# Transformer layer with two attention branches, gates, norms and feed-forward

A Trainium2 kernel in Tile, and a series of changes to it. Each change is traced through the code, then its result is given.

The kernel computes one layer for 512 tokens: two attention branches (`unit_a` and `unit_b`), gates, an output projection, layer norms and a feed-forward part. Operands are split into high and low `F32R` parts, so that a few PE matmuls accumulate a near-fp32 product in PSUM; ACT and DVE evacuate, mask, exponentiate and normalise, POOL moves small statistics, and SP loads weights. Every step is registered through `Program.op` with read and write tokens, and an op depends, apart from the ops named in `after`, only on earlier ops that used exactly the same tokens. Most SBUF tiles come from one slab tag of 77 slots and PSUM tiles from eight banks, both divided into classes. The word list `ORDER` fixes the sequence in which projections, turns and attention units are registered.

## The inputs

The reference program's inputs, by name, type and shape:

~~~text
x: float32 [1, 512, 1024]
w_in: float32 [1, 1024, 3840]
a_sink: float32 [1, 16]
w_gate: float32 [1, 1024, 2048]
b_gate: float32 [1, 2048]
w_br_a: float32 [1, 1024, 1024]
w_br_b: float32 [1, 256, 1024]
w_out: float32 [1, 1024, 1024]
ln1_g: float32 [1, 1024]
ln1_b: float32 [1, 1024]
w_ff_gate: float32 [1, 1024, 2816]
w_ff_up: float32 [1, 1024, 2816]
w_ff_down: float32 [1, 2816, 1024]
ln2_g: float32 [1, 1024]
ln2_b: float32 [1, 1024]
~~~

## The kernel

This version passes the check below. Parts that the changes do not touch are left out, as marked.

~~~python
import heapq
from collections import deque
from contextlib import ExitStack
import concourse.bass as bass
import concourse.tile as tile
from concourse import mybir
from concourse._compat import with_exitstack
F32 = mybir.dt.float32
F32R = mybir.dt.float32r
BF16 = mybir.dt.bfloat16
AF = mybir.ActivationFunctionType
ALU = mybir.AluOpType
P = 128
S = 512
D = 1024
KD = D // P
DFF = 2816
NFF = DFF // P
NR = 4
ALPHA = 2.0 ** 0.25
LN_EPS = 1e-5
BIG = 3.0e38
U_KA = 0
U_QA = U_KA + 2
U_VA = U_QA + 8
U_QKB = U_VA + 2
U_V0 = U_QKB + 12
U_VB = U_V0 + 2
U_GATE = U_VB + 4
U_BRA = U_GATE + 16
U_BRB = U_BRA + 8
U_OUT = U_BRB + 2
U_FF = U_OUT + 8
U_DOWN = U_FF + 2 * NFF
N_UNITS = U_DOWN + NFF
PE, ACT, DVE, POOL, SP = "PE", "ACT", "DVE", "POOL", "SP"
HOP, HOP_PE, SAME = 0.20, 0.33, 0.11
BIAS = 0.2
SPARE, SPARE2 = 18, 8
BRANCHES = "a0 a1 a2 b0 a3 b1 b2 a4 b3 b4 a5 b5 b6 a6 b7 a7"
N_BEGIN = 2
N_HALF = 3
N_LAST1, N_LAST = 5, 4
BANKS = dict(dense=3, s=2, tb=2, o=1, d=8)
UNITS = 2
SPIN = 4
CUTS = ((0, 128), (128, 256), (256, 512))
FIRST = {("k", 0): (-1000, -998.2, -997.2), ("q", 0): (-998.8, -998.1, -997.1), ("v", 0): (-998.7, -998, -997),
         ("k", 1): (-996.9,), ("q", 1): (-996.7,), ("v", 1): (-996.6,),
         "x": (-999.9, -998.5, -997.5, -996.95, -996.8, -996.5, -996.4, -996.3)}
N_WS, N_WHL, N_ATT, N_WHL1, N_TWO = 6, 16, 16, 40, 4
N_CHUNK, N_PAIR, N_WF, N_WS2, N_WHL2 = 3, 3, 9, 9, 20
STEPS = {6 * c + f: [(c, n) for n in ns] for c in range(3)
         for f, ns in ((6, (0, 1)), (7, (2,)), (8, (3,)), (9, (4,)), (10, (5,)), (11, (6,))) if 6 * c + f < 22}
STEPS[21] = [(2, 4), (2, 5), (2, 6)]
ORDER = """
VA q1 T G q2 A0 q3 q4 G k1 T G A1 q5 G q6 q7 T A2 G G A3 G
Q00 K00 T V Q01 K01 T Q02 K02 T V0 B0 B1 g2 Q10 K10 T Q11 K11 T Q12 K12 T B2 B3 g7
"""
class Buf:
    def __init__(self, kind, cls, make):
        self.keys, self.make = (kind,) + (cls if isinstance(cls, tuple) else (cls,)), make
        self.tile = None
        self.users = 0
        self.end = 0.0
    @property
    def t(self):
        return self.tile
class Op:
    __slots__ = ("alts", "fn", "prio", "left", "ready", "succ", "bufs", "new", "done", "eng", "strict", "moves", "urgent")
class Program:
    def __init__(self, limits):
        self.limits = limits
        self.used = {k: 0 for k in limits}
        self.ops = []
        self.writer, self.readers = {}, {}
        self.T = 0.0
        self.spare = SPARE
        self.strict = False
        self.urgent = False
    @staticmethod
    def buf_of(tok):
        return tok[0] if isinstance(tok, tuple) else tok
    def op(self, alts, fn, reads=(), writes=(), prio=0.0, after=(), abs_prio=None, moves=0.0):
        o = Op()
        o.urgent = self.urgent
        o.alts, o.fn = alts, fn
        o.prio = (self.T + prio if abs_prio is None else abs_prio, len(self.ops))
        o.ready, o.done, o.eng = 0.0, None, None
        deps = set(a for a in after if a is not None)
        for t in reads:
            deps.update(self.writer.get(t, ()))
        for t in writes:
            deps.update(self.writer.get(t, ()))
            deps.update(self.readers.get(t, ()))
        deps.discard(o)
        for t in reads:
            self.readers.setdefault(t, []).append(o)
        for t in writes:
            self.writer[t] = [o]
            self.readers[t] = []
        o.bufs, o.new = [], []
        o.strict, o.moves = self.strict, moves
        for t in list(reads) + list(writes):
            b = self.buf_of(t)
            if b not in o.bufs:
                o.bufs.append(b)
                b.users += 1
        o.succ = []
        o.left = len(deps)
        for d in deps:
            d.succ.append(o)
        self.ops.append(o)
        return o
# ... lines 115 to 137 left out
    def run(self):
# ... lines 139 to 143 left out
        dma = [0.0, 0.0]
        def add(o):
            heapq.heappush(times, o.ready)
            for e, _ in o.alts:
                pending[e].append(o)
# ... lines 149 to 233 left out
    def stuck(self, pending):
        raise RuntimeError("no operation can go on: " + str(self.used) + str(
            {e: [(o.prio, [b.keys for b in o.bufs if b.tile is None]) for o in v[:6]]
             for e, v in pending.items()}))
def act(n, psum=False, extra=0):
    return (0.052 if psum else 0.094) + 0.000833 * n + 0.093 * extra
def dve(n, fast=False, extra=0.0):
    return 0.069 + (0.00074 if fast else 0.00104) * n + extra
def pe(n):
    return max(0.11, 0.0133 + n / 2400)
@with_exitstack
def hybrid_layer(ctx: ExitStack, tc: tile.TileContext, wpack, xT, xtok, sink, bgate,
# ... lines 246 to 248 left out
    slab = ctx.enter_context(tc.tile_pool(name="slab", bufs=1))
    dram = ctx.enter_context(tc.tile_pool(name="dram", bufs=1, space=bass.MemoryType.DRAM))
    psum = ctx.enter_context(tc.tile_pool(name="psum", bufs=8, space=bass.MemoryType.PSUM))
    N_SLOT = 85 - 2 * N_TWO
# ... lines 253 to 258 left out
    def name(s):
        cnt[0] += 1
        return f"{s}{cnt[0]}"
    def slot(dt=F32, cls=None):
        cls = cls or "gen"
        return Buf("slot", cls, lambda: slab.tile([P, S], dt, tag="slab", bufs=N_SLOT, name=name("sl")))
    def bank(cls):
        return Buf("bank", cls, lambda: psum.tile([P, S], F32, tag="bank", bufs=8, name=name("ps")))
    def two(dt=F32R):
        return Buf("two", None, lambda: slab.tile([P, 2, S], dt, tag="two", bufs=N_TWO, name=name("tw")))
    def x4():
        return Buf("x4", None, lambda: slab.tile([P, 4, S], F32R, tag="x4", bufs=4, name=name("x4")))
    def stats():
        return Buf("st", None, lambda: slab.tile([P, 96], F32, tag="st", bufs=4, name=name("st")))
    def fixed(shape, nm):
        b = Buf("fixed", None, None)
        b.tile = slab.tile(shape, F32, tag=nm, bufs=1, name=nm)
        return b
    def copy(eng, dst, src):
        if eng == ACT:
            nc.scalar.activation(dst, src, AF.Copy)
        else:
            nc.vector.tensor_copy(dst, src)
    def f32(ap):
        return ap.bitcast(F32)
    def load(b, src, cost=0.73, prio=0.0, abs_prio=None, dst=None, after=()):
        return op([(SP, cost)], lambda e: nc.sync.dma_start(dst() if dst else b.t, src), writes=[b],
                  prio=prio, abs_prio=abs_prio, after=after)
    def cp_alts(n, ps=False):
        return [(ACT, act(n, ps)), (DVE, dve(n, not ps))]
    def cp64():
        return [(ACT, act(S, extra=1.3)), (DVE, 0.45)]
    def split(src, h, l, prio=0.0, abs_prio=None, hold=()):
        op(cp_alts(S), lambda e: copy(e, h.t, src.t), reads=[src], writes=[h, *hold], prio=prio,
           abs_prio=abs_prio)
        op([(DVE, dve(S))], lambda e: nc.vector.tensor_tensor(l.t, src.t, f32(h.t), op=ALU.subtract),
           reads=[src, h], writes=[l], prio=prio, abs_prio=abs_prio)
    LOOK, LOOK_E, LOOK_W, LOOK_U, LOOK_T = 130.0, 80.0, 30.0, 15.0, (-300.0, -118.0, -114.5, -108.0)
    def half_unit(u, j, look=LOOK):
        st, h, l = slot(F32, "ws"), slot(F32R, "whl"), slot(F32R, "whl")
        load(st, wpack[u, :, j * S:(j + 1) * S], prio=-look)
        split(st, h, l, prio=-look, hold=[(l, "room")])
        return h, l
# ... lines 302 to 320 left out
    def wtok(b, c):
        for c0, c1 in pieces.get(b, ()):
            if c0 <= c < c1:
                return (b, c0)
        return b
    def unit(u, look=LOOK):
        return [half_unit(u, 0, look), half_unit(u, 1, look)]
# ... lines 328 to 331 left out
    warm = slab.tile([P, S], BF16, tag="warm", bufs=1, name="warm")
# ... lines 333 to 336 left out
    def spin(e):
        for i in range(2):
            mm(wps.t, warm[:, :P], warm, start=True, stop=True)
# ... lines 340 to 344 left out
    def xtok_of(k):
        return [(xh4[k // 4], k % 4), (xl4[k // 4], k % 4)]
# ... lines 347 to 368 left out
    op([(DVE, 0.06)], lambda e: nc.vector.memset(eps.t, LN_EPS), writes=[eps], abs_prio=-2000)
    def feat_k(ps, wu, k, mov, toks, nk=KD, col=None, n0=0, n1=S):
        j, c = col(k) if col else (k // 4, (k % 4) * P)
        wh, wl = wu[j]
        mh, ml = mov[0][k], mov[1][k]
        def go(e):
            a, b = wh.t[:, c:c + P], wl.t[:, c:c + P]
            x0, x1 = mh()[:, n0:n1], ml()[:, n0:n1]
            o = ps.t[:, n0:n1]
            mm(o, a, x0, start=(k == 0), stop=False)
            mm(o, a, x1, start=False, stop=False)
            mm(o, b, x0, start=False, stop=(k == nk - 1))
        op([(PE, 3 * pe(n1 - n0))], go, reads=[wtok(wh, c), wtok(wl, c), *toks(k)], writes=[ps])
        pr.T += 3 * pe(n1 - n0)
    XM = (xh, xl)
    def feat_x(ps, wu):
        for k in range(KD):
            feat_k(ps, wu, k, XM, xtok_of)
    EV, NOW = -100.0, -300.0
    SHUF = [*range(8, 16), *range(0, 8), *range(24, 32), *range(16, 24)]
    class Turn:
        def __init__(self):
            self.m, self.t = [], slot()
        def add(self, ps, post, *args):
            raw, n = slot(), len(self.m)
            op(cp_alts(S, True), lambda e: copy(e, raw.t, ps.t), reads=[ps], writes=[raw], prio=EV)
            for hh in range(2):
                op([(SP, 0.1)], lambda e, a=64 * hh, d=32 * n + 16 * hh: nc.sync.dma_start(
                    self.t.t[d:d + 16], raw.t[a:a + 16]), reads=[raw], writes=[(self.t, n, hh)], prio=EV)
            heads = [tuple(slot(F32R) for _ in range(2 - (post is q_post))) for _ in range(2)]
            self.m.append((raw, heads, post, args))
            return [post.head(h, hh, *args) for hh, h in enumerate(heads)]
        def turn(self):
            n = len(self.m)
            t, w = self.t, slot()
            r = slice(0, 32 * n)
            toks = [(t, i, hh) for i in range(n) for hh in range(2)]
            op([(DVE, dve(S, extra=0.03))], lambda e: nc.vector.stream_shuffle(w.t[r], t.t[r], SHUF), reads=toks,
               writes=[w], prio=EV)
            op([(DVE, dve(S))], lambda e: nc.vector.tensor_tensor(t.t[r], t.t[r], cosT.t[r], op=ALU.mult),
               reads=[*toks, *[(cosT, i) for i in range(8)]], writes=[t], prio=EV)
            op([(DVE, dve(S))], lambda e: nc.vector.tensor_tensor(w.t[r], w.t[r], sinT.t[r], op=ALU.mult),
               reads=[w, *[(sinT, i) for i in range(8)]], writes=[w], prio=EV)
            op([(DVE, dve(S))], lambda e: nc.vector.tensor_tensor(t.t[r], t.t[r], w.t[r], op=ALU.add),
               reads=[t, w], writes=[t], prio=EV)
            for i, (raw, heads, post, args) in enumerate(self.m):
                for hh in range(2):
                    op([(SP, 0.1)], lambda e, raw=raw, a=64 * hh, d=32 * i + 16 * hh: nc.sync.dma_start(
                        raw.t[a:a + 16], t.t[d:d + 16]), reads=[t, raw], writes=[(raw, hh)], prio=EV)
                post(raw, heads, *args)
    def view(ap, nt, src):
        if nt == 0:
            return ap
        if src:
            return ap.rearrange("p (r t i) -> p t r i", r=4, t=nt)
        return ap.rearrange("p (t r i) -> p t r i", r=4, t=nt)
    def q_post(R, heads, nt, kv_half):
        for hh in range(2):
            a = 64 * hh
# ... lines 428 to 437 left out
    q_post.head = lambda h, hh, nt, kv_half: (h[0], 64 * kv_half[hh])
    def k_post(R, heads, nt):
        for hh in range(2):
            a, c = 64 * hh, 64 - 64 * hh
            t, kl = heads[hh]
            for d, key in ((a, "h"), (c, "d")):
                op(cp64(), lambda e, t=t, a=a, d=d: copy(
                    e, view(t.t[d:d + 64], nt, False), view(R.t[a:a + 64], nt, True)),
                   reads=[R, (R, hh)], writes=[(t, key), (kl, "room" + key)], prio=EV)
            op([(DVE, dve(S, extra=0.11))], lambda e, t=t, kl=kl, a=a: nc.vector.tensor_tensor(
                view(kl.t[a:a + 64], nt, False), view(R.t[a:a + 64], nt, True),
                view(f32(t.t[a:a + 64]), nt, False), op=ALU.subtract),
               reads=[R, (R, hh), (t, "h")], writes=[(kl, "h")], prio=EV)
            op(cp64(), lambda e, kl=kl, a=a, c=c: copy(e, kl.t[c:c + 64], f32(kl.t[a:a + 64])),
               reads=[(kl, "h")], writes=[(kl, "d")], prio=EV)
    k_post.head = lambda h, hh, nt: h
    def k_sides(R, heads):
        for hh in range(2):
            a, c = 64 * hh, 64 - 64 * hh
            for i, t in enumerate(heads[hh]):
                src = lambda i=i, a=a: R.t[a:a + 64, 256 * i:256 * i + 256].rearrange("p (r c) -> p r c", r=2)
                at = lambda d, x, t=t: t.t[d:d + 64].rearrange("p (r x c) -> p r x c", r=2, x=2)[:, :, x]
                for d, key in ((a, "h"), (c, "d")):
                    op([(ACT, act(256, extra=1.3)), (DVE, 0.26)], lambda e, d=d, src=src, at=at: copy(e, at(d, 0), src()),
                       reads=[R, (R, hh)], writes=[(t, key)], prio=EV)
                op([(DVE, dve(256, extra=0.08))], lambda e, src=src, at=at, a=a: nc.vector.tensor_tensor(
                    at(a, 1), src(), f32(at(a, 0)), op=ALU.subtract), reads=[R, (R, hh), (t, "h")],
                   writes=[(t, "l")], prio=EV)
                op([(ACT, act(256, extra=1.3)), (DVE, 0.26)], lambda e, at=at, a=a, c=c: copy(
                    e, at(c, 1), f32(at(a, 1))), reads=[(t, "l")], writes=[(t, "m")], prio=EV)
    k_sides.head = lambda h, hh: h
    def scores(o_of, q, qc, k, kc, n):
        (qt, hr), (kt, kl) = q, k
        def go():
            o = o_of()
            mm(o, qt.t[:, qc:qc + P], kt.t[:, kc:kc + n], start=True, stop=False, skip_group_check=True)
            mm(o, qt.t[:, qc:qc + P], kl.t[:, kc:kc + n], start=False, stop=True, skip_group_check=True)
        return go, [(qt, "h"), (qt, "l"), (kt, "h"), (kt, "d"), (kl, "h"), (kl, "d")]
    def turned_values(u, nt, turn_by=0, done=None):
        src = []
        w = S // nt
        for i in range(2):
            ps = done
            if i or not done:
                ps = bank("dense")
                feat_x(ps, unit(u + i))
            t = slot()
            def evac(e, t=t, ps=ps):
                s = view(ps.t, nt, True)
                if turn_by:
                    copy(e, view(t.t[:, turn_by * w:], nt - turn_by, False), s[:, :nt - turn_by])
                    copy(e, view(t.t[:, :turn_by * w], turn_by, False), s[:, nt - turn_by:])
                else:
                    copy(e, view(t.t, nt, False), s)
            op(cp_alts(S, True), evac, reads=[ps], writes=[t], prio=EV)
            src.append(t)
        res = []
        for b in range(NR):
            pb = bank("tb")
            def turn(e, pb=pb, b=b):
                for i in range(2):
                    nc.tensor.transpose(pb.t[:, i * P:(i + 1) * P], src[i].t[:, b * P:(b + 1) * P], ident.t)
            op([(PE, 0.22)], turn, reads=[*src, ident], writes=[pb])
            res.append(value_split(pb))
        return res
    def value_split(pb, c0=0):
        t = slot(F32R)
        v = lambda: t.t.rearrange("p (h c) -> p h c", h=4)
# ... lines 506 to 511 left out
        return t
    def vtok(t):
        return [(t, "h"), (t, "l")]
    def token_values():
# ... lines 516 to 524 left out
        for r in range(NR):
            ps = bank("dense")
            for k in range(KD):
                wh, wl = parts_[k]
                def go(e, ps=ps, k=k, wh=wh, wl=wl, r=r):
                    a, b = xh[k]()[:, r * P:(r + 1) * P], xl[k]()[:, r * P:(r + 1) * P]
                    mm(ps.t, a, wh.t, start=(k == 0), stop=False)
                    mm(ps.t, a, wl.t, start=False, stop=False)
                    mm(ps.t, b, wh.t, start=False, stop=(k == KD - 1))
# ... lines 534 to 538 left out
    exps, lasts = [], []
    def normalise(p_of, tok, n, f_of, ftok):
        def go(e):
            if e == ACT:
                nc.scalar.activation(p_of(), p_of(), AF.Copy, scale=f_of())
            else:
                nc.vector.tensor_scalar(p_of(), p_of(), f_of(), None, op0=ALU.mult)
        op([(ACT, act(n, extra=1)), (DVE, dve(n, True))], go, reads=[tok, ftok], writes=[tok])
    def turned_probs(srcs, toks):
        pb = bank("tb")
        def go(e):
            for i, s in enumerate(srcs):
                nc.tensor.transpose(pb.t[:, i * P:(i + 1) * P], s(), ident.t)
        op([(PE, 0.37)], go, reads=[*toks, ident], writes=[pb])
        h, l = slot(F32R, "att"), slot(F32R, "att")
        op(cp_alts(S, True), lambda e: copy(e, h.t, pb.t), reads=[pb], writes=[h, (l, "room")])
        op([(DVE, dve(S))], lambda e: nc.vector.tensor_tensor(l.t, pb.t, f32(h.t), op=ALU.subtract),
           reads=[pb, h], writes=[l])
        return h, l
    oa2 = [two(F32) for _ in range(4)]
    obT = [slot(F32, "res") for _ in range(2)]
    def unit_a(g, b, qs, kk, vs):
        kbs = [t for t in (b - 1, b, b + 1) if 0 <= t < NR]
        n = len(kbs) * P
        m0 = (kbs[0] - b + 1) * P
        U = Buf("unit", None, lambda: True)
        st = stats()
        ps_ = []
        for h in range(4):
            sb, p = bank("s"), slot(F32, "att")
            ps_.append(p)
            go, toks = scores(lambda sb=sb: sb.t[:, :n], qs[h], b * P, kk, kbs[0] * P, n)
            op([(PE, 2 * pe(n))], lambda e, go=go: go(), reads=toks + ([(U, 0)] if h else []),
               writes=[sb] + ([] if h else [(U, 0)]))
            c = 4 * g + h
            op([(POOL, 0.13)], lambda e, p=p, c=c: nc.gpsimd.tensor_copy(p.t[:, n:n + 1], nsink.t[:, c:c + 1]),
               reads=[nsink, (U, 0)], writes=[(p, "s")])
            op([(DVE, dve(n, extra=0.06))], lambda e, p=p, sb=sb, c=c, h=h: nc.vector.tensor_tensor_reduce(
                out=p.t[:, :n], in0=sb.t[:, :n], in1=mA.t[:, m0:m0 + n], scale=-0.125,
                scalar=nsink.t[:, c:c + 1], op0=ALU.add, op1=ALU.min, accum_out=st.t[:, h:h + 1]),
               reads=[sb, mA, nsink, (p, "s")], writes=[p, (st, "m", h)])
            exps.append(op([(ACT, act(n + 1, extra=2))], lambda e, p=p, h=h: nc.scalar.activation(
                p.t[:, :n + 1], p.t[:, :n + 1], AF.Exp, bias=st.t[:, h:h + 1], scale=-1.0,
                accum_out=st.t[:, 4 + h:5 + h]), reads=[p, (st, "m", h)], writes=[p, (st, "l", h)]))
        op([(DVE, 0.12)], lambda e: nc.vector.reciprocal(st.t[:, 8:12], st.t[:, 4:8]),
           reads=[(st, "l", h) for h in range(4)], writes=[(st, "r")])
        for h in range(4):
            normalise(lambda h=h: ps_[h].t[:, :n], ps_[h], n, lambda h=h: st.t[:, 8 + h:9 + h], (st, "r"))
        o = bank("o")
        for j, kb in enumerate(kbs):
            hh, ll = turned_probs([lambda h=h, j=j: ps_[h].t[:, j * P:(j + 1) * P] for h in range(4)], ps_)
            def pv(e, j=j, kb=kb, hh=hh, ll=ll):
                v = vs[kb].t.rearrange("p (h c) -> p h c", h=4)[:, g, :]
                mm(o.t, v, hh.t, start=(j == 0), stop=False)
                mm(o.t, v, ll.t, start=False, stop=(j == len(kbs) - 1))
            op([(PE, 2 * pe(S))], pv, reads=[hh, ll, *vtok(vs[kb])], writes=[o])
        t = slot(F32, "att")
        op(cp_alts(S, True), lambda e: copy(e, t.t[0:64], o.t[64:128]), reads=[o], writes=[t])
        def add(e):
            for a in range(2):
                dst = oa2[g].t[64 * a:64 * a + 64].rearrange("p m (r t i) -> p m r t i", r=4, t=4)[:, :, :, b]
                x, y = [v[0:64].rearrange("p (m a r i) -> p m a r i", m=2, a=2, r=4)[:, :, a] for v in (o.t, t.t)]
                nc.vector.tensor_tensor(dst, x, y, op=ALU.add)
        lasts.append(op([(DVE, 0.67)], add, reads=[o, t, (U, 0)], writes=[(oa2[g], b)]))
    def unit_b(hs, q, k, v0, v1, v2):
        U = Buf("unit", None, lambda: True)
        st = stats()
        pn = [slot(F32, "att"), slot(F32, "att")]
        pd = [slot(F32, "att"), slot(F32, "att")]
        win = [(64, 256), (0, 256), (0, 256), (0, 192)]
        def zero(e):
            nc.gpsimd.memset(pn[0].t[:, 0:64], 0.0)
            nc.gpsimd.memset(pn[1].t[:, 448:512], 0.0)
        op([(POOL, 0.3)], zero, reads=[(q[2][0], "l"), (k[2][1], "m")], writes=[(pn[0], "z"), (pn[1], "z"), (U, 0)])
        for half in range(2):
            sb = bank("s")
            gos, toks = [], []
            for b in (2 * half, 2 * half + 1):
                w0, w1 = win[b]
                c = (b % 2) * 256
                go, tk = scores(lambda sb=sb, c=c, w0=w0, w1=w1: sb.t[:, c + w0:c + w1],
                                q[0], b * P, k[0], b * P - 64 + w0, w1 - w0)
                gos.append(go)
                toks += tk
            op([(PE, 4 * pe(256))], lambda e, gos=gos: [g() for g in gos], reads=toks + [(U, 0)], writes=[sb])
            for b in (2 * half, 2 * half + 1):
                w0, w1 = win[b]
                c = (b % 2) * 256
                op([(DVE, dve(256, extra=0.06))], lambda e, sb=sb, b=b, c=c, w0=w0, w1=w1, half=half:
                   nc.vector.tensor_tensor_reduce(
                       out=pn[half].t[:, c + w0:c + w1], in0=sb.t[:, c + w0:c + w1], in1=mB.t[:, w0:w1],
                       scale=-0.125, scalar=BIG, op0=ALU.add, op1=ALU.min, accum_out=st.t[:, b:b + 1]),
                   reads=[sb, mB, (pn[half], "z")], writes=[(pn[half], b), (st, "m", b)])
                exps.append(op([(ACT, act(256, extra=2))], lambda e, b=b, c=c, w0=w0, w1=w1, half=half:
                            nc.scalar.activation(
                                pn[half].t[:, c + w0:c + w1], pn[half].t[:, c + w0:c + w1], AF.Exp,
                                bias=st.t[:, b:b + 1], scale=-1.0, accum_out=st.t[:, 16 + b:17 + b]),
                    reads=[(pn[half], b), (st, "m", b)], writes=[(pn[half], b), (st, "l", b)]))
        for half in range(2):
            for r in (2 * half, 2 * half + 1):
                c = (r % 2) * 256
                sb = bank("s")
                def go(e, sb=sb, r=r, c=c):
                    for g in (1, 2):
                        mm(sb.t.rearrange("p (x g c) -> p x g c", x=2, g=2)[:, :, g - 1],
                           q[g][0].t[:, r * P:(r + 1) * P],
                           k[g][r // 2].t[:, c:c + 256].rearrange("p (x c) -> p x c", x=2),
                           start=True, stop=True, skip_group_check=True)
                toks = [(q[g][0], w) for g in (1, 2) for w in "hl"] + [(k[g][r // 2], w) for g in (1, 2) for w in "hdlm"]
                op([(PE, 2 * pe(256))], go, reads=toks + [(U, 0)], writes=[sb])
                op([(DVE, dve(256))], lambda e, sb=sb, c=c, half=half: nc.vector.tensor_tensor(
                    pd[half].t[:, c:c + 256], sb.t[:, 0:256], mB.t[:, 256:512], op=ALU.add), reads=[sb, mB],
                   writes=[(pd[half], r)])
                op([(DVE, dve(256, extra=0.06))], lambda e, sb=sb, r=r, c=c, half=half:
                   nc.vector.tensor_tensor_reduce(
                       out=pd[half].t[:, c:c + 256], in0=sb.t[:, 256:512], in1=pd[half].t[:, c:c + 256],
                       scale=-0.125, scalar=BIG, op0=ALU.add, op1=ALU.min, accum_out=st.t[:, 4 + r:5 + r]),
                   reads=[sb, (pd[half], r)], writes=[(pd[half], r), (st, "m", 4 + r)])
                exps.append(op([(ACT, act(256, extra=2))], lambda e, r=r, c=c, half=half: nc.scalar.activation(
                    pd[half].t[:, c:c + 256], pd[half].t[:, c:c + 256], AF.Exp, bias=st.t[:, 4 + r:5 + r],
                    scale=-1.0, accum_out=st.t[:, 20 + r:21 + r]),
                    reads=[(pd[half], r), (st, "m", 4 + r)], writes=[(pd[half], r), (st, "l", 4 + r)]))
        for r in range(NR):
            def cross(e, r=r):
                for b in range(NR):
                    x, y = slice(32 * b, 32 * b + 32), slice(32 * r, 32 * r + 32)
                    nc.gpsimd.tensor_copy(st.t[x, 12 + r:29 + r:16], st.t[y, b:17 + b:16])
                    nc.gpsimd.tensor_copy(st.t[y, 8 + b:25 + b:16], st.t[x, 4 + r:21 + r:16])
            op([(POOL, 2.07)], cross, reads=[(st, w, i) for w in "ml" for i in range(8)],
               writes=[(st, "x", r)])
        def merge1(e):
            t = st.t
            nc.vector.tensor_tensor(t[:, 32:40], t[:, 0:8], t[:, 8:16], op=ALU.min)
            nc.vector.tensor_tensor(t[:, 40:48], t[:, 32:40], t[:, 0:8], op=ALU.subtract)
            nc.vector.tensor_tensor(t[:, 48:56], t[:, 32:40], t[:, 8:16], op=ALU.subtract)
# ... lines 674 to 682 left out
        op([(DVE, 0.74)], merge2, reads=[(st, "d")], writes=[(st, "f")])
        for b in range(NR):
            half, c = b // 2, (b % 2) * 256
            w0, w1 = win[b]
            normalise(lambda half=half, c=c, w0=w0, w1=w1: pn[half].t[:, c + w0:c + w1], (pn[half], b), 256,
                      lambda b=b: st.t[:, 88 + b:89 + b], (st, "f"))
        for r in range(NR):
            half, c = r // 2, (r % 2) * 256
            normalise(lambda half=half, c=c: pd[half].t[:, c:c + 256], (pd[half], r), 256,
                      lambda r=r: st.t[:, 92 + r:93 + r], (st, "f"))
        o = bank("o")
        for g, vs in ((1, v1), (2, v2)):
            hh, ll = turned_probs(
                [lambda r=r, g=g: pd[r // 2].t[:, (r % 2) * 256 + (g - 1) * P:(r % 2) * 256 + g * P]
                 for r in range(NR)], [(pd[r // 2], r) for r in range(NR)])
            def pv(e, g=g, vs=vs, hh=hh, ll=ll):
                for r in range(NR):
                    v = vs[r].t.rearrange("p (h c) -> p h c", h=4)[:, hs, :]
                    c = slice(r * P, (r + 1) * P)
                    mm(o.t[:, c], v, hh.t[:, c], start=(g == 1 and r == 0), stop=False, skip_group_check=True)
                    mm(o.t[:, c], v, ll.t[:, c], start=False, stop=False, skip_group_check=True)
            op([(PE, 8 * pe(P))], pv, reads=[hh, ll] + [x for t in vs for x in vtok(t)], writes=[o])
        def window(b, low):
            half, c = b // 2, (b % 2) * 256 + (0 if low else P)
            return lambda: pn[half].t[:, c:c + P]
        for ms in ((1, 2), (3, 0)):
            srcs, toks = [], []
            for m in ms:
                prs = [(m - 1, False), (m, True)] if m else [(0, True), (3, False)]
                for b, low in prs:
                    srcs.append(window(b, low))
                    toks += [(pn[b // 2], b), (pn[b // 2], "z")]
            hh, ll = turned_probs(srcs, toks)
            def pv(e, ms=ms, hh=hh, ll=ll):
                for n, m in enumerate(ms):
                    v = v0[m].t.rearrange("p (h c) -> p h c", h=4)[:, hs, :]
                    dst = o.t.rearrange("p (r b i) -> p r b i", r=4, b=4)
                    dst = dst[:, :, m - 1:m + 1] if m else dst[:, :, 0:4:3]
                    for part in (hh, ll):
                        src = part.t[:, n * 256:(n + 1) * 256].rearrange("p (b r i) -> p r b i", b=2, r=4)
                        mm(dst, v, src, start=False, stop=(m == 0 and part is ll), skip_group_check=True)
            op([(PE, 4 * pe(256))], pv, reads=[hh, ll] + [x for m in ms for x in vtok(v0[m])], writes=[o])
        t = slot(F32, "att")
        op(cp_alts(S, True), lambda e: copy(e, t.t[0:64], o.t[64:128]), reads=[o], writes=[t])
        a = 64 * (hs % 2)
        lasts.append(op([(DVE, dve(S))], lambda e: nc.vector.tensor_tensor(
            obT[hs // 2].t[a:a + 64], o.t[0:64], t.t[0:64], op=ALU.add),
            reads=[o, t, (U, 0)], writes=[(obT[hs // 2], hs % 2)]))
    gz = {}
    away = {}
    def gate(f, put=False):
        ps = bank("dense")
        feat_x(ps, unit(U_GATE + f))
        t = slot()
        gz[f] = t
        op([(ACT, act(S, True, 1))], lambda e: nc.scalar.activation(t.t, ps.t, AF.Identity, bias=bg.t[:, f:f + 1]),
           reads=[ps, bg], writes=[t], prio=EV)
        if put:
            d = Buf("dram", None, lambda: dram.tile([P, S], F32, name=name("gz")))
            op([(SP, 0.73)], lambda e: nc.sync.dma_start(d.t, t.t), reads=[t], writes=[d], prio=EV)
            away[f] = d
    def dense(u, *post):
        ps = bank("dense")
        feat_x(ps, unit(u))
        return env["turn"].add(ps, *post)
# ... lines 748 to 755 left out
    def step(w):
# ... lines 757 to 771 left out
        elif w[0] in "gG":
            for _ in range(int(w[1:] or 1)):
                gate(env["gate"], w[0] == "G")
                env["gate"] += 1
        elif w[0] in "QK":
            pair, g = int(w[1]), int(w[2])
            u = U_QKB + 6 * pair + 2 * g + (w[0] == "K")
            if w[0] == "Q":
                env["qs"][pair, g] = dense(u, q_post, 4 if g == 0 else 0, (0, 1))
            else:
                env["ks"][pair, g] = dense(u, k_sides) if g else dense(u, k_post, 8)
        elif w == "V0":
            env["v0"] = turned_values(U_V0, 8, 1)
        elif w == "V":
            env["v1"], env["v2"] = token_values()
        elif w[0] == "B":
            hs = int(w[1])
            unit_b(hs, [env["qs"][hs // 2, g][hs % 2] for g in range(3)],
                   [env["ks"][hs // 2, g][hs % 2] for g in range(3)], env["v0"], env["v1"], env["v2"])
    for w in ORDER.split():
        step(w)
    def free_all(e):
        pr.limits.update(gen=N_SLOT - N_WS2 - N_WHL, ws=N_WS2, whl=N_WHL1)
        pr.spare = SPARE2
# ... lines 796 to 803 left out
    def moving(parts):
        return ([lambda p=p: p[0].t for p in parts], [lambda p=p: p[1].t for p in parts])
# ... lines 806 to 813 left out
    MA = moving(sa)
# ... lines 815 to 841 left out
    for i, w in enumerate(words):
        if "b" in w and not wb:
            sb_ = [split_of(t, [(t, 0), (t, 1)], -20) for t in obT]
            MB = moving(sb_)
# ... lines 846 to 852 left out
    def ln_vectors(gsrc, bsrc, after):
        res = []
        for src in (gsrc, bsrc):
            for j in range(2):
                b = slot()
                load(b, src[j * S:(j + 1) * S].partition_broadcast(P), after=[after], prio=-30)
                res.append(b)
        return res[0:2], res[2:4]
    def tok_major(nk, last, us_of, u0, g, b, finish, fine, alpha=ALPHA):
        acc = {(t, j): bank("d") for t in range(NR) for j in range(2)}
        def kmm(k, t, j, c0, c1, us, wu):
            wh, wl = wu[j]
            ps = acc[t, j]
            def go(e):
                a0, a1 = us[0].t[:, t * P:(t + 1) * P], us[1].t[:, t * P:(t + 1) * P]
                o = ps.t[:, c0:c1]
                mm(o, a0, wh.t[:, c0:c1], start=(k == 0), stop=False, skip_group_check=True)
                mm(o, a0, wl.t[:, c0:c1], start=False, stop=False, skip_group_check=True)
                mm(o, a1, wh.t[:, c0:c1], start=False, stop=(k == nk - 1), skip_group_check=True)
            op([(PE, 3 * pe(c1 - c0))], go, reads=[*us, wh, wl], writes=[ps])
            pr.T += 3 * pe(c1 - c0)
        for k in range(nk - last):
            us = us_of(k)
            wu = unit(u0 + k)
            for t in range(NR):
                for j in range(2):
                    kmm(k, t, j, 0, S, us, wu)
        res = [(k, us_of(k), unit(u0 + k, LOOK if last < nk else LOOK_E)) for k in range(nk - last, nk)]
        for t in range(NR):
            pr.urgent = t == NR - 1
            st = stats()
            pieces = [(0, 0, S), (1, 0, S)]
            toks = []
            for n, (j, c0, c1) in enumerate(pieces):
                ps, z = acc[t, j], xt[t, j]
                for k, us, wu in res:
                    kmm(k, t, j, c0, c1, us, wu)
                toks.append(z)
                w = c1 - c0
                op([(DVE, dve(w))], lambda e, z=z, ps=ps, c0=c0, c1=c1: nc.vector.scalar_tensor_tensor(
                    z.t[:, c0:c1], z.t[:, c0:c1], alpha, ps.t[:, c0:c1], op0=ALU.mult, op1=ALU.add),
                   reads=[z, ps], writes=[z], prio=NOW)
                op([(DVE, dve(w))], lambda e, z=z, st=st, n=n, c0=c0, c1=c1: nc.vector.bn_stats(
                    st.t[:, 6 * n:6 * n + 6], z.t[:, c0:c1]), reads=[z], writes=[(st, n)], prio=NOW)
            np_ = len(pieces)
            op([(DVE, 0.14)], lambda e, st=st, np_=np_: nc.vector.bn_aggr(st.t[:, 32:34], st.t[:, 0:6 * np_]),
               reads=[(st, n) for n in range(np_)], writes=[(st, "a")], prio=NOW)
# ... lines 900 to 920 left out
        pr.urgent = False
    def copy_by_act(dst, src, n, ps, reads, writes, prio=EV):
        op([(ACT, act(n, ps))], lambda e: copy(ACT, dst(), src()), reads=reads, writes=writes, prio=prio)
    h1h4, h1l4 = [x4(), x4()], [x4(), x4()]
    h1f = {(j, n): [slot(), slot()] for j in range(2) for n in range(2)}
    def turn_h1(t, j, c0, c1, tok):
        pb = bank("tb")
        z = xt[t, j]
        def go(e):
            for kk in range(4):
                nc.tensor.transpose(pb.t[:, kk * P:(kk + 1) * P], z.t[:, kk * P:(kk + 1) * P], ident.t)
# ... lines 932 to 934 left out
        def minus(e):
            if e == ACT:
                nc.scalar.activation(h1h4[j].t[:, :, c], src(), AF.Copy, scale=-1.0)
            else:
                nc.vector.tensor_scalar(h1h4[j].t[:, :, c], src(), -1.0, None, op0=ALU.mult)
# ... lines 940 to 954 left out
    HP = S // 2
    LO, HI = slice(0, HP), slice(HP, S)
    su, uf = {}, {}
    silus = {}
    def tt(dst, x, y, o, reads, writes, w=HP, prio=EV):
        op([(DVE, dve(w))], lambda e: nc.vector.tensor_tensor(dst(), x(), y(), op=o), reads=reads, writes=writes,
           prio=prio)
    def parts(h, l, src, reads, n, prio, whole=True):
        copy_by_act(h[0], src, n, False, reads, [h[1], l[2]], prio)
        tt(l[0], src, lambda: f32(h[0]()), ALU.subtract, [*reads, h[1]], [l[1]], n, prio)
    def hl(st, prio):
        h, l = slot(F32R, "whl"), slot(F32R, "whl")
        parts((lambda: h.t, h), (lambda: l.t, l, (l, "room")), lambda: st.t, [st], S, prio)
        return h, l
    TP = {}
# ... lines 970 to 980 left out
    def token_forms():
        def hl2(sts, prio):
            res = []
            for st in sts:
                res.append(hl_in(st, [(st, 0), (st, 1)], prio))
            return res
        b11, b12, b21, b22 = (h1f[0, 0], h1f[0, 1], h1f[1, 0], h1f[1, 1])
        al = lambda st: [(st, 0), (st, 1)]
        def diff(dst, x, y, prio):
            tt(lambda: dst.t, lambda: x.t, lambda: y.t, ALU.subtract, al(x) + al(y), al(dst), S, prio)
        p1, p2, p3, p4 = LOOK_T
# ... lines 992 to 1004 left out
    def tokens_of(kind):
# ... lines 1006 to 1011 left out
        return mk(h1h4), mk(h1l4), [(h[j], t) for h in (h1h4, h1l4) for t in (2 * n, 2 * n + 1)]
    def add_from(dst, u, j, prio):
        return op([(POOL, 1.0)], lambda e: nc.gpsimd.dma_start(
            dst.t, wpack[u, :, j * S:(j + 1) * S], accum_op=ALU.add), reads=[dst], writes=[dst], prio=prio,
            moves=1.5)
    class Quad:
        def __init__(self, f):
            self.f, self.A, self.w = f, {}, {}
# ... lines 1020 to 1022 left out
            def fetch(u, j):
                st = slot(F32, "ws")
                load(st, wpack[u, :, j * S:(j + 1) * S], prio=-LOOK)
                return st
# ... lines 1027 to 1038 left out
        def banks(self, cls):
            self.y, self.xz = bank(cls), bank(cls)
            self.t, self.v = slot(), slot()
        def product(self, s, b, ps, tok, c, first):
            h, l = self.A[s]
            bh, bl, toks = tokens_of(b)
            def go(e, ks=range(4)):
                o = ps.t[:, c]
                for k in ks:
                    wh, wl = h.t[:, k * P:(k + 1) * P], l.t[:, k * P:(k + 1) * P]
                    mm(o, wh, bh[k](), start=(first and k == 0), stop=False, skip_group_check=True)
                    mm(o, wh, bl[k](), start=False, stop=False, skip_group_check=True)
                    mm(o, wl, bh[k](), start=False, stop=(k == 3), skip_group_check=True)
# ... lines 1052 to 1081 left out
    def keep(f, u):
        if f >= 2 * N_PAIR * N_CHUNK:
            su[f] = split_of(u, [(u, 1), (u, 2)])
        else:
            uf[f] = u
    class Chunk:
        STEPS = (("A12", "B21", "x", True, [(0, 0)]), ("A11", "B11", "y", True, [(0, 0)]),
# ... lines 1089 to 1091 left out
        def __init__(self, c):
            self.c, self.pairs = c, range(N_PAIR * c, N_PAIR * (c + 1))
            self.W, self.banks, self.p = {}, {}, {}
        def fetch(self, i, r, j):
            st = Buf("slot", ("gen", "wf"), lambda: slab.tile([P, S], F32, tag="slab", bufs=N_SLOT, name=name("wf")))
            load(st, wpack[U_DOWN + 2 * i + r, :, j * S:(j + 1) * S], prio=-LOOK_W,
                 after=[silus[2 * N_PAIR * self.c + 1]])
            self.W[i, r, j] = st
            return st
# ... lines 1101 to 1148 left out
        def step(self, n):
# ... lines 1150 to 1152 left out
            for a in range(2):
# ... lines 1154 to 1156 left out
                for m in range(N_PAIR):
                    (ah, al, toks), w = forms[m], wh[m]
                    def go(e, ps=ps, ah=ah, al=al, w=w, a=a, m=m):
                        x0, x1 = ah()[:, a * P:(a + 1) * P], al()[:, a * P:(a + 1) * P]
                        mm(ps.t, x0, w[0].t, start=(first and m == 0), stop=False, skip_group_check=True)
                        mm(ps.t, x0, w[1].t, start=False, stop=False, skip_group_check=True)
                        mm(ps.t, x1, w[0].t, start=False, stop=(m == N_PAIR - 1), skip_group_check=True)
# ... lines 1164 to 1176 left out
    STAGES = (("A11", "A12"), ("S1",), ("S2",), ("S3",), ("S4",), ("A22",))
    H = N_HALF
# ... lines 1179 to 1205 left out
    op([(ACT, 1.4)], lambda e: nc.scalar.activation(spare.t, eps.t, AF.Sqrt), reads=[eps], writes=[spare],
       after=[silu])
    def store(t, j, c0, c1, tok):
        op([(SP, 0.73 * (c1 - c0) / S)], lambda e: nc.sync.dma_start(
            out[t, :, j * S + c0:j * S + c1], xt[t, j].t[:, c0:c1]), reads=[tok])
# ... lines 1211 to 1244 left out
    def cols(w, c0):
        return w[:, c0:c0 + 128].reshape(8, 128, 128).transpose(1, 0, 2).reshape(128, 1024)
# ... lines 1247 to 1269 left out
def kernel(x, w_in, a_sink, w_gate, b_gate, w_br_a, w_br_b, w_out, ln1_g, ln1_b,
# ... lines 1271 to 1291 left out
    for name, v in feeds.items():
        v = np.ascontiguousarray(v)
        arrays[name] = v
        args.append(nc.dram_tensor(name, v.shape, mybir.dt.from_np(v.dtype), kind="ExternalInput").ap())
    out = nc.dram_tensor("out", (4, 128, 1024), F32, kind="ExternalOutput").ap()
# ... lines 1297 to 1302 left out
~~~

## The check

Each version is built for the chip and then run in the instruction-level simulator with its race detector on. The run must end, and the outputs must be finite and agree with the reference within bounds. A version can fail by a data race (a PSUM bank conflict among them), a semaphore race, a deadlock, NaN or inf, wrong values, a read of memory that it has not written, or a refusal by the build. The simulator fills memory that was never written with NaN and refuses most reads of bytes that still belong to an earlier tile. Tile gives a tile its slot at its first write; tiles of one tag take their slots in the order in which the code first writes them, while other ready work may be reordered; a deadlock over slots is found when the kernel is built.

## Change 1, to the kernel above

~~~diff
--- before.py
+++ after.py
@@ -43,6 +43,7 @@
 N_LAST1, N_LAST = 5, 4
 BANKS = dict(dense=3, s=2, tb=2, o=1, d=8)
 UNITS = 2
+D_BANK = "s"
 SPIN = 4
 CUTS = ((0, 128), (128, 256), (256, 512))
 FIRST = {("k", 0): (-1000, -998.2, -997.2), ("q", 0): (-998.8, -998.1, -997.1), ("v", 0): (-998.7, -998, -997),
@@ -55,7 +56,7 @@
 STEPS[21] = [(2, 4), (2, 5), (2, 6)]
 ORDER = """
 VA q1 T G q2 A0 q3 q4 G k1 T G A1 q5 G q6 q7 T A2 G G A3 G
-Q00 K00 T V Q01 K01 T Q02 K02 T V0 B0 B1 g2 Q10 K10 T Q11 K11 T Q12 K12 T B2 B3 g7
+Q00 K00 T V Q02 K02 T V0 Q01 K01 T B0 B1 g Q10 K10 T g Q12 K12 T Q11 K11 T B2 B3 g7
 """
 class Buf:
     def __init__(self, kind, cls, make):
@@ -555,6 +556,22 @@
         op([(DVE, dve(S))], lambda e: nc.vector.tensor_tensor(l.t, pb.t, f32(h.t), op=ALU.subtract),
            reads=[pb, h], writes=[l])
         return h, l
+    def turned_sides(srcs, toks):
+        pb = bank("tb")
+        def go(e):
+            for i, s in enumerate(srcs):
+                nc.tensor.transpose(pb.t[:, i * P:(i + 1) * P], s(), ident.t)
+        op([(PE, 0.37)], go, reads=[*toks, ident], writes=[pb])
+        res = []
+        for i in range(2):
+            t = slot(F32R, "att")
+            src = lambda i=i: pb.t[:, 256 * i:256 * i + 256].rearrange("p (r c) -> p r c", r=2)
+            at = lambda j, t=t: t.t.rearrange("p (r x c) -> p r x c", r=2, x=2)[:, :, j]
+            op(cp_alts(256, True), lambda e, src=src, at=at: copy(e, at(0), src()), reads=[pb], writes=[(t, "h")])
+            op([(DVE, dve(256))], lambda e, src=src, at=at: nc.vector.tensor_tensor(
+                at(1), src(), f32(at(0)), op=ALU.subtract), reads=[pb, (t, "h")], writes=[(t, "l")])
+            res.append(t)
+        return res
     oa2 = [two(F32) for _ in range(4)]
     obT = [slot(F32, "res") for _ in range(2)]
     def unit_a(g, b, qs, kk, vs):
@@ -690,18 +707,27 @@
             half, c = r // 2, (r % 2) * 256
             normalise(lambda half=half, c=c: pd[half].t[:, c:c + 256], (pd[half], r), 256,
                       lambda r=r: st.t[:, 92 + r:93 + r], (st, "f"))
-        o = bank("o")
+        o, od = bank("o"), [bank(D_BANK), bank(D_BANK)]
         for g, vs in ((1, v1), (2, v2)):
-            hh, ll = turned_probs(
+            hl_ = turned_sides(
                 [lambda r=r, g=g: pd[r // 2].t[:, (r % 2) * 256 + (g - 1) * P:(r % 2) * 256 + g * P]
                  for r in range(NR)], [(pd[r // 2], r) for r in range(NR)])
-            def pv(e, g=g, vs=vs, hh=hh, ll=ll):
-                for r in range(NR):
-                    v = vs[r].t.rearrange("p (h c) -> p h c", h=4)[:, hs, :]
-                    c = slice(r * P, (r + 1) * P)
-                    mm(o.t[:, c], v, hh.t[:, c], start=(g == 1 and r == 0), stop=False, skip_group_check=True)
-                    mm(o.t[:, c], v, ll.t[:, c], start=False, stop=False, skip_group_check=True)
-            op([(PE, 8 * pe(P))], pv, reads=[hh, ll] + [x for t in vs for x in vtok(t)], writes=[o])
+            for i in range(2):
+                def pv(e, g=g, vs=vs, hl_=hl_, i=i):
+                    for r in (2 * i, 2 * i + 1):
+                        v = vs[r].t.rearrange("p (h c) -> p h c", h=4)[:, hs, :]
+                        c = slice((r % 2) * 256, (r % 2) * 256 + 256)
+                        mm(od[i].t[:, c], v, hl_[i].t[:, c], start=(g == 1 and r % 2 == 0), stop=(g == 2),
+                           skip_group_check=True)
+                op([(PE, 2 * pe(256))], pv, reads=[(hl_[i], "h"), (hl_[i], "l")] + [x for r in (2 * i, 2 * i + 1)
+                                                                             for x in vtok(vs[r])], writes=[od[i]])
+        x = slot(F32, "att")
+        for i in range(2):
+            sides = lambda j, i=i: od[i].t.rearrange("p (r x c) -> p r x c", r=2, x=2)[:, :, j]
+            to = lambda i=i: x.t[:, 256 * i:256 * i + 256].rearrange("p (r c) -> p r c", r=2)
+            op(cp_alts(256, True), lambda e, sides=sides, to=to: copy(e, to(), sides(1)), reads=[od[i]], writes=[(x, i)])
+            op([(DVE, dve(256))], lambda e, sides=sides, to=to: nc.vector.tensor_tensor(
+                to(), to(), sides(0), op=ALU.add), reads=[od[i], (x, i)], writes=[(x, i)])
         def window(b, low):
             half, c = b // 2, (b % 2) * 256 + (0 if low else P)
             return lambda: pn[half].t[:, c:c + P]
~~~

The change reorders the second `ORDER` line and moves the probability-value products of groups 1 and 2 in `unit_b` out of `o` into two `od` banks, summed into `x`. Two things are to be checked: whether the accumulation in `o` is opened by a matmul with `start=True`, and whether the sum held in `x` enters what is written to `obT`.

After the diff the only writers of `o` are the two window ops, with `ms` equal to `(1, 2)` and `(3, 0)`. They issue eight matmuls, and all eight carry `start=False`. The matmuls of groups 1 and 2, which held `start=(g == 1 and r == 0)`, now write `od`. The PSUM tiles that `bank` makes share the eight buffers of tag "bank", so `o` lies where an earlier tile was accumulated or transposed. The Trainium skill's PSUM page states that an opening matmul clears the written-bits, and that a matmul without that flag adds where the bit is set. The matmul for `m` = 1 with `hh` therefore accumulates onto bytes that still belong to the earlier tile, and the simulator refuses that read. A chip would silently add to the stale contents where their bits are set.

`x` receives `od[0]` and `od[1]`, yet no later op reads it: `t` copies `o.t[64:128]`, and `obT` gets `o.t[0:64]` plus `t`. Groups 1 and 2 are lost. This second fault shows only when outputs are compared, while the accumulation into `o` stops the run earlier.

Verdict: it reads memory that it has not written, or goes out of bounds.

Result: the version read memory that it had not written, or went out of bounds.

~~~text
RuntimeError: Attempt to read data for psum tensor ps769_3325 (id: 183) accessed memory that's potentially conflicting with
  - ps729_3066 (line 267, id: 176)
~~~

## Change 2, to the kernel above

~~~diff
--- before.py
+++ after.py
@@ -55,7 +55,7 @@
 STEPS[21] = [(2, 4), (2, 5), (2, 6)]
 ORDER = """
 VA q1 T G q2 A0 q3 q4 G k1 T G A1 q5 G q6 q7 T A2 G G A3 G
-Q00 K00 T V Q01 K01 T Q02 K02 T V0 B0 B1 g2 Q10 K10 T Q11 K11 T Q12 K12 T B2 B3 g7
+Q00 K00 T Q01 K01 T Q02 K02 T V0 V B0 B1 g2 Q10 K10 T Q11 K11 T Q12 K12 T B2 B3 g7
 """
 class Buf:
     def __init__(self, kind, cls, make):
@@ -395,7 +395,7 @@
             for hh in range(2):
                 op([(SP, 0.1)], lambda e, a=64 * hh, d=32 * n + 16 * hh: nc.sync.dma_start(
                     self.t.t[d:d + 16], raw.t[a:a + 16]), reads=[raw], writes=[(self.t, n, hh)], prio=EV)
-            heads = [tuple(slot(F32R) for _ in range(2 - (post is q_post))) for _ in range(2)]
+            heads = [tuple(slot(F32R) for _ in range(1 + (post is k_post))) for _ in range(2)]
             self.m.append((raw, heads, post, args))
             return [post.head(h, hh, *args) for hh, h in enumerate(heads)]
         def turn(self):
@@ -451,21 +451,6 @@
             op(cp64(), lambda e, kl=kl, a=a, c=c: copy(e, kl.t[c:c + 64], f32(kl.t[a:a + 64])),
                reads=[(kl, "h")], writes=[(kl, "d")], prio=EV)
     k_post.head = lambda h, hh, nt: h
-    def k_sides(R, heads):
-        for hh in range(2):
-            a, c = 64 * hh, 64 - 64 * hh
-            for i, t in enumerate(heads[hh]):
-                src = lambda i=i, a=a: R.t[a:a + 64, 256 * i:256 * i + 256].rearrange("p (r c) -> p r c", r=2)
-                at = lambda d, x, t=t: t.t[d:d + 64].rearrange("p (r x c) -> p r x c", r=2, x=2)[:, :, x]
-                for d, key in ((a, "h"), (c, "d")):
-                    op([(ACT, act(256, extra=1.3)), (DVE, 0.26)], lambda e, d=d, src=src, at=at: copy(e, at(d, 0), src()),
-                       reads=[R, (R, hh)], writes=[(t, key)], prio=EV)
-                op([(DVE, dve(256, extra=0.08))], lambda e, src=src, at=at, a=a: nc.vector.tensor_tensor(
-                    at(a, 1), src(), f32(at(a, 0)), op=ALU.subtract), reads=[R, (R, hh), (t, "h")],
-                   writes=[(t, "l")], prio=EV)
-                op([(ACT, act(256, extra=1.3)), (DVE, 0.26)], lambda e, at=at, a=a, c=c: copy(
-                    e, at(c, 1), f32(at(a, 1))), reads=[(t, "l")], writes=[(t, "m")], prio=EV)
-    k_sides.head = lambda h, hh: h
     def scores(o_of, q, qc, k, kc, n):
         (qt, hr), (kt, kl) = q, k
         def go():
@@ -609,7 +594,7 @@
         def zero(e):
             nc.gpsimd.memset(pn[0].t[:, 0:64], 0.0)
             nc.gpsimd.memset(pn[1].t[:, 448:512], 0.0)
-        op([(POOL, 0.3)], zero, reads=[(q[2][0], "l"), (k[2][1], "m")], writes=[(pn[0], "z"), (pn[1], "z"), (U, 0)])
+        op([(POOL, 0.3)], zero, reads=[(q[2][0], "l"), (k[2][1], "d")], writes=[(pn[0], "z"), (pn[1], "z"), (U, 0)])
         for half in range(2):
             sb = bank("s")
             gos, toks = [], []
@@ -779,7 +764,7 @@
             if w[0] == "Q":
                 env["qs"][pair, g] = dense(u, q_post, 4 if g == 0 else 0, (0, 1))
             else:
-                env["ks"][pair, g] = dense(u, k_sides) if g else dense(u, k_post, 8)
+                env["ks"][pair, g] = dense(u, k_post, 8 if g == 0 else 0)
         elif w == "V0":
             env["v0"] = turned_values(U_V0, 8, 1)
         elif w == "V":
~~~

The change removes `k_sides`, prepares the keys of groups 1 and 2 with `k_post`, and places `V` after `V0` in `ORDER`. Two things are to be checked: whether the tokens that `unit_b` names for `k[g]` order its reads after the writes of `k_post`, and whether the slices of `k[g][r // 2]` in its score matmuls match the layout that `k_post` writes.

`k_post` writes `(t, "h")`, `(t, "d")`, `(kl, "h")` and `(kl, "d")`. For `k[g]` equal to `(t, kl)`, `unit_b` reads `(k[g][r // 2], w)` for `w` in "hdlm", so `t` is covered for `r` = 0, 1 and `kl` for `r` = 2, 3. Nobody writes "l" or "m" of these key tiles, and those add no edge. `zero` reads `(k[2][1], "d")`, which the last copy writes. The reads are ordered after the writes.

With `nt` = 0, `k_post` puts the high parts of all 512 keys in `t`, residue `r` at columns `r * P`, and the low parts in `kl` at the same columns. The score matmuls still take `k[g][r // 2].t[:, c:c + 256]` as two sides of 128 columns, and the two DVE ops add both sides. For `r` = 0 these sides are the high keys of residues 0 and 1; for `r` = 1, of residues 2 and 3. For `r` = 2 they are the low parts of residues 0 and 1, and for `r` = 3 of 2 and 3. Every score of groups 1 and 2 sums the wrong keys, so the probabilities and the output are wrong.

Verdict: it gives wrong values.

Result: the version gave wrong values.

~~~text
output 0 (1, 512, 1024): relative error 7.888e-02 (under 2e-2 is asked for); farthest at (0, 141, 1023): 4.703000068664551 for -4.360074996948242
~~~

## Change 3, to the kernel above

~~~diff
--- before.py
+++ after.py
@@ -55,7 +55,7 @@
 STEPS[21] = [(2, 4), (2, 5), (2, 6)]
 ORDER = """
 VA q1 T G q2 A0 q3 q4 G k1 T G A1 q5 G q6 q7 T A2 G G A3 G
-Q00 K00 T V Q01 K01 T Q02 K02 T V0 B0 B1 g2 Q10 K10 T Q11 K11 T Q12 K12 T B2 B3 g7
+Q00 K00 T Q01 K01 T Q02 K02 T V0 V B0 B1 g2 Q10 K10 T Q11 K11 T Q12 K12 T B2 B3 g7
 """
 class Buf:
     def __init__(self, kind, cls, make):
@@ -395,7 +395,7 @@
             for hh in range(2):
                 op([(SP, 0.1)], lambda e, a=64 * hh, d=32 * n + 16 * hh: nc.sync.dma_start(
                     self.t.t[d:d + 16], raw.t[a:a + 16]), reads=[raw], writes=[(self.t, n, hh)], prio=EV)
-            heads = [tuple(slot(F32R) for _ in range(2 - (post is q_post))) for _ in range(2)]
+            heads = [tuple(slot(F32R) for _ in range(1 + (post is k_post))) for _ in range(2)]
             self.m.append((raw, heads, post, args))
             return [post.head(h, hh, *args) for hh, h in enumerate(heads)]
         def turn(self):
@@ -451,21 +451,6 @@
             op(cp64(), lambda e, kl=kl, a=a, c=c: copy(e, kl.t[c:c + 64], f32(kl.t[a:a + 64])),
                reads=[(kl, "h")], writes=[(kl, "d")], prio=EV)
     k_post.head = lambda h, hh, nt: h
-    def k_sides(R, heads):
-        for hh in range(2):
-            a, c = 64 * hh, 64 - 64 * hh
-            for i, t in enumerate(heads[hh]):
-                src = lambda i=i, a=a: R.t[a:a + 64, 256 * i:256 * i + 256].rearrange("p (r c) -> p r c", r=2)
-                at = lambda d, x, t=t: t.t[d:d + 64].rearrange("p (r x c) -> p r x c", r=2, x=2)[:, :, x]
-                for d, key in ((a, "h"), (c, "d")):
-                    op([(ACT, act(256, extra=1.3)), (DVE, 0.26)], lambda e, d=d, src=src, at=at: copy(e, at(d, 0), src()),
-                       reads=[R, (R, hh)], writes=[(t, key)], prio=EV)
-                op([(DVE, dve(256, extra=0.08))], lambda e, src=src, at=at, a=a: nc.vector.tensor_tensor(
-                    at(a, 1), src(), f32(at(a, 0)), op=ALU.subtract), reads=[R, (R, hh), (t, "h")],
-                   writes=[(t, "l")], prio=EV)
-                op([(ACT, act(256, extra=1.3)), (DVE, 0.26)], lambda e, at=at, a=a, c=c: copy(
-                    e, at(c, 1), f32(at(a, 1))), reads=[(t, "l")], writes=[(t, "m")], prio=EV)
-    k_sides.head = lambda h, hh: h
     def scores(o_of, q, qc, k, kc, n):
         (qt, hr), (kt, kl) = q, k
         def go():
@@ -609,7 +594,7 @@
         def zero(e):
             nc.gpsimd.memset(pn[0].t[:, 0:64], 0.0)
             nc.gpsimd.memset(pn[1].t[:, 448:512], 0.0)
-        op([(POOL, 0.3)], zero, reads=[(q[2][0], "l"), (k[2][1], "m")], writes=[(pn[0], "z"), (pn[1], "z"), (U, 0)])
+        op([(POOL, 0.3)], zero, reads=[(q[2][0], "l"), (k[2][1], "d")], writes=[(pn[0], "z"), (pn[1], "z"), (U, 0)])
         for half in range(2):
             sb = bank("s")
             gos, toks = [], []
@@ -635,25 +620,22 @@
                                 bias=st.t[:, b:b + 1], scale=-1.0, accum_out=st.t[:, 16 + b:17 + b]),
                     reads=[(pn[half], b), (st, "m", b)], writes=[(pn[half], b), (st, "l", b)]))
         for half in range(2):
+            sb = bank("s")
+            gos, toks = [], []
+            for r in (2 * half, 2 * half + 1):
+                for g in (1, 2):
+                    c = (r % 2) * 256 + (g - 1) * P
+                    go, tk = scores(lambda sb=sb, c=c: sb.t[:, c:c + P], q[g], r * P, k[g], r * P, P)
+                    gos.append(go)
+                    toks += tk
+            op([(PE, 8 * pe(P))], lambda e, gos=gos: [g() for g in gos], reads=toks + [(U, 0)], writes=[sb])
             for r in (2 * half, 2 * half + 1):
                 c = (r % 2) * 256
-                sb = bank("s")
-                def go(e, sb=sb, r=r, c=c):
-                    for g in (1, 2):
-                        mm(sb.t.rearrange("p (x g c) -> p x g c", x=2, g=2)[:, :, g - 1],
-                           q[g][0].t[:, r * P:(r + 1) * P],
-                           k[g][r // 2].t[:, c:c + 256].rearrange("p (x c) -> p x c", x=2),
-                           start=True, stop=True, skip_group_check=True)
-                toks = [(q[g][0], w) for g in (1, 2) for w in "hl"] + [(k[g][r // 2], w) for g in (1, 2) for w in "hdlm"]
-                op([(PE, 2 * pe(256))], go, reads=toks + [(U, 0)], writes=[sb])
-                op([(DVE, dve(256))], lambda e, sb=sb, c=c, half=half: nc.vector.tensor_tensor(
-                    pd[half].t[:, c:c + 256], sb.t[:, 0:256], mB.t[:, 256:512], op=ALU.add), reads=[sb, mB],
-                   writes=[(pd[half], r)])
                 op([(DVE, dve(256, extra=0.06))], lambda e, sb=sb, r=r, c=c, half=half:
                    nc.vector.tensor_tensor_reduce(
-                       out=pd[half].t[:, c:c + 256], in0=sb.t[:, 256:512], in1=pd[half].t[:, c:c + 256],
+                       out=pd[half].t[:, c:c + 256], in0=sb.t[:, c:c + 256], in1=mB.t[:, 256:512],
                        scale=-0.125, scalar=BIG, op0=ALU.add, op1=ALU.min, accum_out=st.t[:, 4 + r:5 + r]),
-                   reads=[sb, (pd[half], r)], writes=[(pd[half], r), (st, "m", 4 + r)])
+                   reads=[sb, mB], writes=[(pd[half], r), (st, "m", 4 + r)])
                 exps.append(op([(ACT, act(256, extra=2))], lambda e, r=r, c=c, half=half: nc.scalar.activation(
                     pd[half].t[:, c:c + 256], pd[half].t[:, c:c + 256], AF.Exp, bias=st.t[:, 4 + r:5 + r],
                     scale=-1.0, accum_out=st.t[:, 20 + r:21 + r]),
@@ -779,7 +761,7 @@
             if w[0] == "Q":
                 env["qs"][pair, g] = dense(u, q_post, 4 if g == 0 else 0, (0, 1))
             else:
-                env["ks"][pair, g] = dense(u, k_sides) if g else dense(u, k_post, 8)
+                env["ks"][pair, g] = dense(u, k_post, 8 if g == 0 else 0)
         elif w == "V0":
             env["v0"] = turned_values(U_V0, 8, 1)
         elif w == "V":
~~~

The change replaces `k_sides` by `k_post` for groups 1 and 2, computes their scores through `scores` with four score blocks per `sb` bank, and places `V` after `V0`. Two things are to be checked: whether each block's pair of matmuls in `sb` is complete before the next `start=True` clears the bank's bits, and whether the slab slots suffice with the new order of first writes.

Each `sb` takes four blocks, at columns 0, 128, 256 and 384 by `c = (r % 2) * 256 + (g - 1) * P`. A closure from `scores` issues its `start=True` matmul and then its `start=False` matmul on the same 128 columns, and `[g() for g in gos]` runs the closures in turn. The Trainium skill's PSUM page says an opening matmul clears the bank's bits but not its data. When a block opens, the previous block has both terms and is not written again. `k_post` with `nt` = 0 keeps the key order, so `r * P` selects the same keys in `kt` and `kl`, and `scores` lists all four of its key tokens.

`1 + (post is k_post)` gives K four tiles and Q two, 18 head tiles per pair. While `V` runs, 18 heads, four `V0` values and eight new values make 30. Later, unchanged by the diff, the turn of `Q12 K12` wants 12 values, two gates, 18 heads and four `Turn` tiles, 36. The moved `V` stays below that peak, and `half_unit` takes weight tiles from other classes, "ws" and "whl".

Verdict: it passes the check.

Result: the version passed the check.

## Change 4, on top of change 3

~~~diff
--- before.py
+++ after.py
@@ -55,7 +55,7 @@
 STEPS[21] = [(2, 4), (2, 5), (2, 6)]
 ORDER = """
 VA q1 T G q2 A0 q3 q4 G k1 T G A1 q5 G q6 q7 T A2 G G A3 G
-Q00 K00 T Q01 K01 T Q02 K02 T V0 V B0 B1 g2 Q10 K10 T Q11 K11 T Q12 K12 T B2 B3 g7
+Q00 K00 T V Q01 K01 T Q02 K02 T V0 B0 B1 g2 Q10 K10 T Q11 K11 T Q12 K12 T B2 B3 g7
 """
 class Buf:
     def __init__(self, kind, cls, make):
@@ -395,7 +395,7 @@
             for hh in range(2):
                 op([(SP, 0.1)], lambda e, a=64 * hh, d=32 * n + 16 * hh: nc.sync.dma_start(
                     self.t.t[d:d + 16], raw.t[a:a + 16]), reads=[raw], writes=[(self.t, n, hh)], prio=EV)
-            heads = [tuple(slot(F32R) for _ in range(1 + (post is k_post))) for _ in range(2)]
+            heads = [tuple(slot(F32R) for _ in range(2 - (post is q_post))) for _ in range(2)]
             self.m.append((raw, heads, post, args))
             return [post.head(h, hh, *args) for hh, h in enumerate(heads)]
         def turn(self):
~~~

The change moves `V` in `ORDER` back ahead of `Q01` and writes the head count in `Turn.add` as `2 - (post is q_post)`. Two things are to be checked: whether the tiles of `token_values` can be held from that earlier point without the slab slots running out, and whether `heads` gives `k_post` and `q_post` the number of tiles each unpacks.

The printed matmuls of `token_values` read `xh`, `xl` and weight parts, all independent of the turns that now follow it, and `half_unit` takes weight tiles from classes "ws" and "whl". It leaves eight value tiles. At the turn of `Q02 K02` these stand beside 18 head tiles (three Q words of two, three K words of four) and the four tiles `raw`, `raw`, `t` and `w` of the turn: 30. During `V0` the count is 18 heads, eight values, two `src` tiles and four new values: 32.

From `B0` on the word list is the one of the version it starts from. There the turn of `Q12 K12` wants 12 values, two gates, 18 heads and four turn tiles: 36. The earlier `V` stays below a demand that is already met.

`2 - (post is q_post)` yields one tile for `q_post`, whose head uses `h[0]`, and two for `k_post`, which unpacks `t, kl = heads[hh]`. With `k_sides` absent, `dense` gets these two posts in the Q and K words, and `1 + (post is k_post)` gave the same one and two.

Verdict: it passes the check.

Result: the version passed the check.

## Change 5, on top of change 4

~~~diff
--- before.py
+++ after.py
@@ -55,7 +55,7 @@
 STEPS[21] = [(2, 4), (2, 5), (2, 6)]
 ORDER = """
 VA q1 T G q2 A0 q3 q4 G k1 T G A1 q5 G q6 q7 T A2 G G A3 G
-Q00 K00 T V Q01 K01 T Q02 K02 T V0 B0 B1 g2 Q10 K10 T Q11 K11 T Q12 K12 T B2 B3 g7
+Q00 K00 T Q01 K01 T Q02 K02 T V0 V B0 B1 g2 Q10 K10 T Q11 K11 T Q12 K12 T B2 B3 g7
 """
 class Buf:
     def __init__(self, kind, cls, make):
@@ -451,6 +451,21 @@
             op(cp64(), lambda e, kl=kl, a=a, c=c: copy(e, kl.t[c:c + 64], f32(kl.t[a:a + 64])),
                reads=[(kl, "h")], writes=[(kl, "d")], prio=EV)
     k_post.head = lambda h, hh, nt: h
+    def k_sides(R, heads):
+        for hh in range(2):
+            a, c = 64 * hh, 64 - 64 * hh
+            for i, t in enumerate(heads[hh]):
+                src = lambda i=i, a=a: R.t[a:a + 64, 256 * i:256 * i + 256].rearrange("p (r c) -> p r c", r=2)
+                at = lambda d, x, t=t: t.t[d:d + 64].rearrange("p (r x c) -> p r x c", r=2, x=2)[:, :, x]
+                for d, key in ((a, "h"), (c, "d")):
+                    op([(ACT, act(256, extra=1.3)), (DVE, 0.26)], lambda e, d=d, src=src, at=at: copy(e, at(d, 0), src()),
+                       reads=[R, (R, hh)], writes=[(t, key)], prio=EV)
+                op([(DVE, dve(256, extra=0.08))], lambda e, src=src, at=at, a=a: nc.vector.tensor_tensor(
+                    at(a, 1), src(), f32(at(a, 0)), op=ALU.subtract), reads=[R, (R, hh), (t, "h")],
+                   writes=[(t, "l")], prio=EV)
+                op([(ACT, act(256, extra=1.3)), (DVE, 0.26)], lambda e, at=at, a=a, c=c: copy(
+                    e, at(c, 1), f32(at(a, 1))), reads=[(t, "l")], writes=[(t, "m")], prio=EV)
+    k_sides.head = lambda h, hh: h
     def scores(o_of, q, qc, k, kc, n):
         (qt, hr), (kt, kl) = q, k
         def go():
@@ -594,7 +609,7 @@
         def zero(e):
             nc.gpsimd.memset(pn[0].t[:, 0:64], 0.0)
             nc.gpsimd.memset(pn[1].t[:, 448:512], 0.0)
-        op([(POOL, 0.3)], zero, reads=[(q[2][0], "l"), (k[2][1], "d")], writes=[(pn[0], "z"), (pn[1], "z"), (U, 0)])
+        op([(POOL, 0.3)], zero, reads=[(q[2][0], "l"), (k[2][1], "m")], writes=[(pn[0], "z"), (pn[1], "z"), (U, 0)])
         for half in range(2):
             sb = bank("s")
             gos, toks = [], []
@@ -761,7 +776,7 @@
             if w[0] == "Q":
                 env["qs"][pair, g] = dense(u, q_post, 4 if g == 0 else 0, (0, 1))
             else:
-                env["ks"][pair, g] = dense(u, k_post, 8 if g == 0 else 0)
+                env["ks"][pair, g] = dense(u, k_sides) if g else dense(u, k_post, 8)
         elif w == "V0":
             env["v0"] = turned_values(U_V0, 8, 1)
         elif w == "V":
~~~

The change brings back `k_sides` for the keys of groups 1 and 2, changes the token that `zero` reads to `"m"`, and places `V` after `V0`. Two things are to be checked: whether the two tiles that `k_sides` fills have the layout that `scores` reads as `kt` and `kl`, and whether the tokens listed by `scores` cover all the writes of `k_sides`.

`k_sides` fills tile `i` with keys `256 * i` to `256 * i + 255`, arranged as `"p (r x c) -> p r x c"`. Tile 0 thus holds, in blocks of 128 columns, the high part of residue 0, its low part, the high part of residue 1 and its low part. Tile 1 holds the same for residues 2 and 3. `scores` unpacks `(kt, kl)` from `k[g]` and reads both at `kc` = `r * P` for 128 columns, as if `kt` held all high parts and `kl` all low parts. For `r` = 0 it sums products with the high keys of residues 0 and 2; for `r` = 1 with the low parts of 0 and 2; for `r` = 2 with the high keys of 1 and 3; for `r` = 3 with their low parts. All scores of groups 1 and 2 are wrong, and so is the output.

`scores` lists only "h" and "d" of the key tiles, while `k_sides` also writes `(t, "l")` and `(t, "m")`. `zero` covers "m" for `k[2][1]` alone, so edges are missing, a second fault. The layout spoils the scores in every order, even with all tiles completely written.

Verdict: it gives wrong values.

Result: the version gave wrong values.

~~~text
output 0 (1, 512, 1024): relative error 8.081e-02 (under 2e-2 is asked for); farthest at (0, 244, 867): -7.271901607513428 for 1.6935607194900513
~~~
